# A change to a kernel

A Trainium2 kernel in raw Bass. Each change is traced through the code before it is run; then its result is given, and at the end why.

## The inputs

From the reference program:

~~~python
D_MODEL = 1024
BATCH = 1
SEQ = 1024
DEPTH = 1
HEAD_DIM = D_MODEL // 16
ATTN_HEADS = 6
ATTN_WIDTH = ATTN_HEADS * HEAD_DIM
ATTN_PATTERNS = ((128, 1), (512, 4), (2048, 16))
HEADS_PER_PATTERN = ATTN_HEADS // len(ATTN_PATTERNS)
CONV_GROUPS = 4
CONV_WIDTH = CONV_GROUPS * HEAD_DIM
CONV_TAPS = 31
LRU_HEADS = 6
LRU_WIDTH = LRU_HEADS * HEAD_DIM
LRU_CONV_TAPS = 4
LRU_C = 8.0
MIX_WIDTH = ATTN_WIDTH + CONV_WIDTH + LRU_WIDTH
D_FF = 4 * D_MODEL
RMS_EPS = 1e-6
LN_EPS = 1e-5
Q0 = 0
K0 = Q0 + ATTN_WIDTH
V0 = K0 + ATTN_WIDTH
CA0 = V0 + ATTN_WIDTH
CG0 = CA0 + CONV_WIDTH
LG0 = CG0 + CONV_WIDTH
LX0 = LG0 + LRU_WIDTH
IN_COLS = LX0 + LRU_WIDTH
DEPTH_2 = 2
N_META = 16
POOL_WIDTH = D_MODEL // 2
POOL_WINDOWS = (2, 4, 8, 16)
POOL_GROUPS = len(POOL_WINDOWS)
POOL_GROUP_DIM = POOL_WIDTH // POOL_GROUPS
N_HEADS = 8
QK_NOPE_DIM = 64
QK_ROPE_DIM = 32
QK_HEAD_DIM = QK_NOPE_DIM + QK_ROPE_DIM
V_HEAD_DIM = 64
MLA_WIDTH = N_HEADS * V_HEAD_DIM
KV_LORA_RANK = 256
def setup_inputs(seed=0):
    out = dict(first_inputs(seed))
    for name, value in second_inputs(seed + 1).items():
        if name != "x":
            out[name + "_2"] = value
    return out
def setup_inputs(seed=0):
    import zlib
    import numpy as np
    out = dict(_drawn_inputs(seed))
    spreads = {}
    factors = {'norm1_g': 5.015,
     'conv_dw_b': 4.877,
     'conv_ln_g': 7.251,
     'conv_ln_b': 8.0,
     'lru_ba': 8.0,
     'lru_bx': 8.0,
     'norm2_g': 3.235,
     'final_g': 2.85,
     'meta_tokens_2': 4.621,
     'norm_gain_2': 8.0,
     'pool_scale_2': 8.0,
     'q_a_norm_gain_2': 8.0,
     'kv_a_norm_gain_2': 8.0,
     'w_q_b_2': 2.707,
     'q_norm_gain_2': 8.0,
     'k_norm_gain_2': 8.0}
    for name, (base, spread) in spreads.items():
        noise = np.random.default_rng([zlib.crc32(name.encode()), seed]).standard_normal(out[name].shape)
        drawn = base * np.exp(spread * noise) if base else spread * noise
        out[name] = __import__('jax').numpy.asarray(drawn.astype(out[name].dtype))
    for name, factor in factors.items():
        out[name] = (out[name] * factor).astype(out[name].dtype)
    return out
~~~

## The kernel

This version passes the check below. Parts that the changes do not touch are left out, as marked.

~~~python
from contextlib import ExitStack
import numpy as np
import concourse.bass as bass
from concourse import mybir
F32 = mybir.dt.float32
F32R = mybir.dt.float32r
I32 = mybir.dt.int32
ALU = mybir.AluOpType
ACT = mybir.ActivationFunctionType
AX = mybir.AxisListType.X
P = 128
DM = 1024
KC = DM // P
T1 = 1024
META = 16
T2 = T1 + META
TP = 1044
TB = -(-TP // P)
LAYERS = 2
PIECES1 = (2, 512)
# ... lines 21 to 27 left out
EPS = 1e-6
# ... lines 29 to 32 left out
PATTERNS = ((128, 1), (512, 4), (2048, 16))
# ... lines 34 to 37 left out
MH, NOPE, ROPE, VD = 8, 64, 32, 64
# ... lines 39 to 53 left out
NPARAM = _columns()
CONST_COLS = dict(ident=0, ones=128, ones96=256, causal=384, after=512, invcnt=640, meta=704)
NCONST = 720
# ... lines 57 to 80 left out
class Count:
    def __init__(self, sem):
        self.sem, self.n, self.reg, self.per = sem, 0, None, 0
    def step(self, k=1):
        self.n += k
    def value(self, back=0):
        n = self.n - back
        return n if self.reg is None else self.reg * self.per + n
    def wait(self, eng, back=0):
        if self.reg is None and self.n - back <= 0:
            return
        eng.wait_ge(self.sem, self.value(back))
class Loop:
# ... lines 94 to 97 left out
    def end(self):
        for c, per in self.counts:
            assert c.n - c.start == per, (c.sem, c.n - c.start, per)
# ... lines 101 to 107 left out
def build(nc, xT, metaT, pos, params, consts, bands, lru_w, wstream, outT):
    with ExitStack() as ctx:
        def sem(name):
            return ctx.enter_context(nc.semaphore(name))
        start = -(-nc.sbuf_base // 64) * 64
        at = [start]
        def place(name, cols, dt=F32, offset=None):
            if offset is None:
                offset = at[0] = -(-at[0] // 32) * 32
                at[0] += 4 * cols
            return nc.alloc_sbuf_tensor_at(name, [P, cols], dt, offset=offset), offset
# ... lines 119 to 126 stand in the diff
        C_, _ = place("shape_consts", NCONST)
        V_, _ = place("params", NPARAM)
        S_, _ = place("small", 64)
        R_, r_at = place("work", NR * RW)
# ... lines 131 to 136 stand in the diff
        R, F, G = chunks(R_, NR, RW), chunks(F_, 8, RW), chunks(G_, 8, RW)
        ident, ones = C_[:, 0:128], C_[:, 128:256]
        ones96 = C_[:, 256:384]
        def param(name, i=0, rows=slice(0, P)):
# ... lines 141 to 143 left out
        QP = 3 * P
# ... lines 145 to 168 left out
        for pc in range(NQP):
            end = min(QP * (pc + 1), TP)
            for j in range(-(-end // P)):
                lo = max(QP * pc, P * j)
# ... lines 173 to 209 left out
        acc = ctx.enter_context(nc.psum_tensor("acc", [P, 2, 3, 512], F32))
        aux = ctx.enter_context(nc.psum_tensor("aux", [P, 2, 512], F32))
# ... lines 212 to 217 left out
        sems = {}
        for name in tuple(f"x_in{j}" for j in range(KC)) + tuple(f"reload{j}" for j in range(KC)) + (
# ... lines 220 to 231 left out
            "rs_k", "rs_q", "k_normed", "q_normed", "k_hi", "q_hi", "k_lo", "q_lo",
            "v_turned", "v_in",
            "rough_ready", "rough_max", "max_ready", "max_turned", "max_row",
            "s_ready", "p_in",
# ... lines 236 to 243 stand in the diff
        ):
            sems[name] = sem(name)
        block = ctx.enter_context(nc.Block())
# ... lines 247 to 255 stand in the diff
        def turns(i, b):
            return sum(TURNS[:2 * i + b + 1])
        SPILL_ORDER = (2, 4, 5, 6, 7, 0, 1, 3)
        SPILLED = (16 * KC, 16 * KC + 16)
        NORM_ORDER = {
            2: (("add", 0), ("norm", 0, 0, 4), ("add", 1), ("norm", 0, 4, 6), ("norm", 0, 6, 8), ("norm", 1, 0, 8)),
# ... lines 262 to 270 left out
        def cut(ap, pieces):
            n, w = pieces
            return ap[:, 0:n * w].rearrange("p (a b) -> p a b", a=n)
# ... lines 274 to 276 left out
        def _(sp):
# ... lines 278 to 294 left out
        def _(pool):
# ... lines 296 to 302 left out
            def split(n, s, landed, parts=4):
                pool.wait_ge(w_in[s], landed)
                if not isinstance(n, int) or n >= 2:
                    pool.wait_ge(sems["unit_done"], n - 1)
                nc.gpsimd.tensor_copy(Wh[:, s, :], Wraw[:, s, :]).then_inc(sems["w_hi_done"], 1)
                pool.wait_ge(sems["w_hi_done"], n + 1)
                low_parts(s, parts)
# ... lines 310 to 337 left out
        def _(pe):
# ... lines 339 to 378 left out
            def wide_two(pieces, arrive, ws, ahead=1):
                for s in range(2):
                    unit.step()
                    unit_hi.step()
                    take(s)
                for k in range(KC):
                    pe.wait_ge(arrive[0], arrive[1] + max(k + 1, ahead))
                    for s in range(2):
                        if k == 0:
                            pe.wait_ge(unit.sem, unit.value(1 - s))
                        ins = chunk_products(s, ws[s], 0, k, k, P, Ah, Al, pieces, k == 0, k == KC - 1)
                        if k == KC - 1:
                            ins.then_inc(sems["unit_done"], 1)
# ... lines 392 to 423 left out
            def await_low():
                pe.wait_ge(unit.sem, unit.value())
            def wide(s, ws, pieces, arrive=None, ks=range(KC), m=P):
                next_unit()
                matrix(s, ws, 0, ks, m, Ah, Al, pieces, arrive, sems["unit_done"])
            def sum_piece(p, cuts):
                a, b = own_columns(p, cuts)
                c["piece_total"].step()
                pe.wait_ge(sems["piece_total"], c["piece_total"].value())
                if p >= 2:
                    pe.wait_ge(sems["piece_scale"], c["piece_total"].value() - 2)
# ... lines 435 to 529 left out
            def norm_sum(s, pieces, squares):
                take(s)
                c["sum_ready"].step()
                pe.wait_ge(sems["sum_ready"], c["sum_ready"].value())
# ... lines 534 to 541 left out
            wide_two(PIECES1, (sems["a_ready"], a0), (0, 1))
# ... lines 543 to 548 left out
            for j in range(3):
                c["to_pe"].step()
                pe.wait_ge(sems["to_pe"], c["to_pe"].value())
                for s, col in ((0, 384), (1, 0)):
                    take(s)
                    for p in range(2):
                        ins = nc.tensor.matmul(acc[:, s, p, :], R[:, 17, col + 128 * j:col + 128 * j + 128],
                                               X[:, 4 + j, p * 512:p * 512 + 512], start=True, stop=True)
                    ins.then_inc(ready[s], 1)
                for s in range(2):
# ... lines 559 to 568 stand in the diff
                        ins = nc.tensor.transpose(aux[:, half, 128 * i:128 * i + 128],
                                                  R[:, 10 + 3 * g, 128 * t:128 * t + 128], ident)
                    ins.then_inc(sems["vt_ready"], 1)
            def pattern_scores(step, b):
# ... lines 573 to 579 stand in the diff
                    bank = acc[:, b, i // 2, 256 * (i % 2):256 * (i % 2) + 256]
                    has = (t > 0) if g == 0 else (t % 2 == 1)
                    if g < 2:
                        kt = t - 1 if has else t
                        nc.tensor.matmul(bank[:, 0:128], q[rows, 128 * t:128 * t + 128],
                                         k[rows, 128 * kt:128 * kt + 128], start=True, stop=True)
# ... lines 586 to 596 stand in the diff
                                                  PROBS[b][:, 256 * i + 128 * part:256 * i + 128 * part + 128], ident)
# ... lines 598 to 626 stand in the diff
                        ins = nc.tensor.matmul(acc[:, p, 2, :], ones, src[j][:, p * 512:p * 512 + 512],
                                               start=(j == 0), stop=(j == 1))
                ins.then_inc(sems["conv_summed"], 1)
            for b in range(2):
                free[b].wait(pe)
# ... lines 632 to 654 stand in the diff
            open_two((1, 0), PIECES1, CUTS1)
            def expand_group(first=False, last=False):
                for j in range(2 if first else 0, FG):
                    wide(j % 2, (j + 1) % 2, PIECES1)
# ... lines 659 to 685 left out
            for l in range(LAYERS):
# ... lines 687 to 691 left out
                if l == 0:
                    pe.wait_ge(sems["x1_total"], 1)
                    pe.wait_ge(sems["piece_scale"], c["piece_total"].value())
# ... lines 695 to 703 left out
                for j in range(4):
                    c["f_ready"].step()
                    pe.wait_ge(sems["f_ready"], c["f_ready"].value())
# ... lines 707 to 730 left out
                def key_value_part(g, pc):
# ... lines 732 to 738 left out
                    for t, j, wt, x in ((0, 0, Wh, Ah), (1, 0, Wh, Al), (0, 1, Wh, Ah), (1, 1, Wh, Al),
                                        (2, 0, Wl, Ah), (2, 1, Wl, Ah)):
                        if g == 0 and pc == 0 and t == 0:
                            pe.wait_ge(sems["a_ready"], a_count + j + 1)
# ... lines 743 to 749 left out
                def query_part(g, pc, part):
# ... lines 751 to 754 left out
                    for j in (2 * part, 2 * part + 1):
                        if g == 0 and pc == 0:
                            pe.wait_ge(sems["a_ready"], a_count + j + 3)
# ... lines 758 to 930 left out
                wide_led(PIECES2, (sems["a_ready"], a_count), (ws(), ws()))
# ... lines 932 to 941 left out
        def _(act):
# ... lines 943 to 948 left out
            def do(ins, name="act_step"):
                ins.then_inc(sems[name], 1)
                c[name].step()
            def after(name="act_step"):
                c[name].wait(act)
# ... lines 954 to 961 left out
            def copy(out, in_, scale=1.0):
                return nc.scalar.activation(out, in_, ACT.Copy, scale=scale)
            def log_and_exp():
                nc.scalar.preload_act_table_set("natural_log_exp_and_others")
            def square(src, j, slots, part=lambda t: t):
                if j > 2:
                    c["sq_free"].step()
                    act.wait_ge(sems["sq_free"], c["sq_free"].value())
                to = slots[0 if j == 0 else 1 + j % 2]
                do(nc.scalar.activation(part(to), src, ACT.Square), "sq_ready")
            def norm_scale(width, pieces, s, rs, dim, n):
                await_ready(s)
                release(nc.scalar.activation(cut(rs, pieces), acc_view(s, pieces), ACT.Ln,
                                             scale=1.0 / dim, bias=eps_col(1e-6, P)), s)
# ... lines 976 to 982 left out
            def norm_pieces(cuts, root=None):
# ... lines 984 to 993 left out
                for at, step in enumerate(NORM_ORDER[n]):
                    p = step[1]
                    cols, own = slice(cuts[p], cuts[p + 1]), slice(*own_columns(p, cuts))
                    if step[0] == "add":
                        for s in range(2):
# ... lines 999 to 1003 left out
                            do(nc.scalar.activation(sq[s][:, own], X[:, KC - 2 + s, cols], ACT.Square,
                                                    scale=1.0 if root is None else root(KC - 2 + s)),
                               "piece_squared")
                    else:
                        for j in range(step[2], step[3]):
                            c["piece_y"].step()
                            act.wait_ge(sems["piece_y"], c["piece_y"].value())
                            do(copy(Ah[:, j, own], y[j % 2][:, own]), "piece_hi")
                    if at in NORM_SCALE_AFTER[n]:
# ... lines 1013 to 1015 left out
                        act.wait_ge(sems["piece_summed"], c["piece_summed"].value())
                        do(nc.scalar.activation(R[:, 10, own], aux[:, p % 2, 0:cuts[p + 1] - cuts[p]], ACT.Ln,
                                                scale=1.0 / DM,
                                                bias=eps_col(EPS, P) if root is None else S_[:, 59:60]))
                        after()
                        do(nc.scalar.activation(R[:, 10, own], R[:, 10, own], ACT.Exp, scale=-0.5), "piece_scale")
            def eps_col(eps, rows):
                col = 60 if eps == 1e-6 else 61
                return S_[0:rows, col:col + 1]
# ... lines 1025 to 1029 left out
            act.wait_ge(sems["to_act"], c["to_act"].value())
# ... lines 1031 to 1038 left out
            def recurrent_gates(j):
                if j:
                    c["to_act"].step()
                    act.wait_ge(sems["to_act"], c["to_act"].value())
                await_ready(0)
                release(nc.scalar.activation(cut(X[:, 0, :], PIECES1), acc_view(0, PIECES1), ACT.Sigmoid,
                                             bias=param("lbx", j)), 0)
                await_ready(1)
                release(nc.scalar.activation(cut(X[:, 7, :], PIECES1), acc_view(1, PIECES1), ACT.Sigmoid,
                                             bias=param("lba", j)), 1)
                do(nc.scalar.activation(R[:, 5 + j, 0:T1], R[:, 5 + j, 0:T1], ACT.Gelu_apprx_tanh), "to_dve")
            def recurrent_decay():
                c["to_act"].step()
                act.wait_ge(sems["to_act"], c["to_act"].value())
                do(nc.scalar.activation(R[:, 18, 0:T1], X[:, 1, 0:T1], ACT.Exp, scale=-1.0))
                do(nc.scalar.activation(R[:, 2, 0:T1], X[:, 1, 0:T1], ACT.Tanh), "to_dve")
            def recurrent_root():
                c["to_act"].step()
                act.wait_ge(sems["to_act"], c["to_act"].value())
                do(nc.scalar.activation(R[:, 3, 0:T1], R[:, 2, 0:T1], ACT.Sqrt), "to_dve")
            for n, what in enumerate(z_order):
# ... lines 1060 to 1071 left out
                else:
# ... lines 1073 to 1077 left out
                    else:
                        u = 512 // d
                        to = slot.rearrange("p (r u) -> p u r", r=d)
# ... lines 1081 to 1091 left out
                        recurrent_gates(j)
                elif 0 <= j < 3:
                    recurrent_decay()
                if n == UNITS_Z - 2:
                    act.wait_ge(sems["lru_done"], 1)
# ... lines 1097 to 1124 stand in the diff
                rows = slice(64 * j, 64 * j + 64)
                d = PATTERNS[g][1]
                nat = R[rows, g, 0:T1]
                src = acc[rows, b, 2, :]
                if d == 1:
                    ins = copy(nat[:, 512 * b:512 * b + 512], src)
                else:
# ... lines 1132 to 1158 stand in the diff
                    log_and_exp()
# ... lines 1160 to 1171 stand in the diff
                unit.step()
                free[s].step()
                free[s].wait(act)
            act.dma_start(R[:, 13, META:T2].bitcast(I32), pos).then_inc(sems["pos_in"], 16)
            for j in range(KC - 2):
                updated(j % 2)
                square(X[:, j, META:T2], j, [t[:, 0:T1] for t in SQ])
                if j == 4:
                    c["to_act"].step()
                    act.wait_ge(sems["to_act"], c["to_act"].value())
# ... lines 1182 to 1184 left out
                    do(nc.scalar.activation(R[rot, 16, 0:TP], R[rot, 17, 0:TP], ACT.Sin,
                                            scale=param("sign", 0, rot)))
# ... lines 1187 to 1216 left out
            do(nc.scalar.activation(R[:, 17, 128:128 + META], aux[:, 1, 0:META], ACT.Ln, scale=1.0 / DM,
                                    bias=eps_col(EPS, P)), "aux_free1")
# ... lines 1219 to 1241 left out
            def by_signal(j):
                c["to_act"].step()
                act.wait_ge(sems["to_act"], c["to_act"].value())
            for l in range(LAYERS):
# ... lines 1246 to 1250 left out
                else:
# ... lines 1252 to 1255 left out
                    act.dma_start(spill_x, X_[:]).then_inc(sems["spilled"], 16)
                act.wait_ge(sems["t_spilled"], 16)
                def residual_scale():
                    act.wait_ge(sems["x1_summed"], 1)
                    for p in range(2):
                        do(nc.scalar.activation(R[:, 13, CUTS1[p]:CUTS1[p + 1]], aux[:, p, :], ACT.Ln,
                                                scale=1.0 / DM, bias=eps_col(EPS, P)), f"aux_free{p}")
# ... lines 1263 to 1298 left out
                act.dma_start(spill_m, X_[:]).then_inc(sems["m_spilled"], 16)
                for j in range(8):
                    await_unit(j % 2)
                    part = lambda t: cut(t, PIECES2)
# ... lines 1303 to 1461 left out
        def _(dve):
# ... lines 1463 to 1469 left out
            def do(ins, name="dve_step"):
                ins.then_inc(sems[name], 1)
                c[name].step()
                c[name].wait(dve)
# ... lines 1474 to 1482 left out
            def from_act():
                c["to_dve"].step()
                dve.wait_ge(sems["to_dve"], c["to_dve"].value())
            def split(src, hi, lo, name):
                do(vec.tensor_copy(hi, src))
                do(vec.tensor_tensor(lo, src, hi.bitcast(F32), ALU.subtract), name)
            def norm_pieces(cuts, gain, down=False):
# ... lines 1490 to 1492 left out
                for step in NORM_ORDER[n]:
                    p = step[1]
                    cols, own = slice(cuts[p], cuts[p + 1]), slice(*own_columns(p, cuts))
                    if step[0] == "add":
                        for s in range(2):
                            x = X[:, KC - 2 + s, cols]
                            if p < n - 1:
                                c["piece_done"].step()
                                dve.wait_ge(sems["piece_done"], c["piece_done"].value())
# ... lines 1502 to 1507 left out
                        for s in range(2):
                            c["piece_squared"].step()
                            dve.wait_ge(sems["piece_squared"], c["piece_squared"].value())
# ... lines 1511 to 1513 left out
                    def low(j):
                        c["piece_hi"].step()
                        dve.wait_ge(sems["piece_hi"], c["piece_hi"].value())
                        do(vec.tensor_tensor(Al[:, j, own], y[j % 2][:, own], Ah[:, j, own].bitcast(F32),
                                             ALU.subtract), "piece_lo")
                    if step[2] == 0:
                        c["piece_scale"].step()
                        dve.wait_ge(sems["piece_scale"], c["piece_scale"].value())
# ... lines 1522 to 1527 left out
            def add_square(j, n, slots, cols, last="sum_ready"):
# ... lines 1529 to 1531 left out
                dve.wait_ge(sems["sq_ready"], c["sq_ready"].value())
# ... lines 1533 to 1535 left out
            def normalise(n, src, gain, rs, y, width):
                c["rs_ready"].step()
                dve.wait_ge(sems["rs_ready"], c["rs_ready"].value())
# ... lines 1539 to 1588 left out
            full = slice(0, T1)
            conv_taps(0, 15)
            taps = 15
            for j in range(3):
# ... lines 1593 to 1595 left out
                do(vec.tensor_scalar(X[:, 1, full], X[:, 7, full], S_[:, 9 + j:10 + j], None, ALU.mult), "to_act")
# ... lines 1597 to 1609 left out
                do(vec.tensor_tensor(X[:, 0, full], X[:, 0, full], R[:, 3, full], ALU.mult))
                do(vec.tensor_tensor_scan(X[:, 1, full], R[:, 18, full], X[:, 0, full], 0.0, ALU.mult, ALU.add))
                do(vec.tensor_tensor(R[:, 5 + j, full], R[:, 5 + j, full], X[:, 1, full], ALU.mult),
                   "to_act" if j < 2 else "lru_done")
            conv_taps(taps, 2 * CONV_TAPS)
            do(vec.tensor_copy(S_[:, 40:41], S_[:, 60:61]), "conv_done")
# ... lines 1616 to 1621 stand in the diff
                lo = 0 if g < 2 else 128
                dve.wait_ge(sems["sc_ready"], 2 * step + b + 1)
                if step:
                    dve.wait_ge(sems["pt_ready"], turns(step - 1, b))
                pb = PROBS[b].rearrange("p (i k) -> p i k", k=256)
# ... lines 1627 to 1629 left out
                do(vec.scalar_tensor_tensor(pb[:, :, lo:256], sc[:, :, lo:256], HD ** -0.5, band,
                                            ALU.mult, ALU.add), "sc_free")
                if g == 0 and b == 0:
                    do(vec.memset(pb[:, 0:1, 0:128], NEG))
                if g == 1:
# ... lines 1635 to 1714 stand in the diff
                do(vec.tensor_tensor(x, acc_view(s, pieces), x, ALU.add), f"free{s}")
            ang, k, sn, cs = R[:, 14, 0:TP], R[:, 13, 0:TP], R[:, 17, 0:TP], R[:, 16, 0:TP]
            magic, pi = 12582912.0, 3.1415925
            c1, c2 = 6.28125, 2029 / 2 ** 20
# ... lines 1719 to 1736 left out
                do(vec.tensor_scalar(cs, ang, pi, -pi, ALU.min, ALU.max), "to_act")
# ... lines 1738 to 1803 left out
            for l in range(LAYERS):
# ... lines 1805 to 1821 left out
                for g in range(4):
# ... lines 1823 to 1827 left out
                    for k in range(g + 1):
                        first += 2 ** k
                        to = bufs[k % 2]
# ... lines 1831 to 1913 left out
                do(vec.tensor_copy(S_[:, 40:41], S_[:, 60:61]), "to_act")
# ... lines 1915 to 2028 left out
                do(vec.tensor_copy(S_[:, 40:41], S_[:, 60:61]), "to_act")
                for j in range(2, 4):
                    split(X[:, j, :], Fy[0][:, j, wide], Fy[1][:, j, wide], "f_ready")
                do(vec.tensor_copy(S_[:, 40:41], S_[:, 60:61]), "to_act")
# ... lines 2033 to 2042 left out
                    do(vec.tensor_tensor(y, y, X[:, j, :], ALU.add), "to_act")
# ... lines 2044 to 2136 left out
    for name, src in (("cdb", "conv_dw_b"), ("clg", "conv_ln_g"), ("clb", "conv_ln_b"), ("lcb", "lru_conv_b"),
                      ("lba", "lru_ba"), ("lbx", "lru_bx"), ("lam", "lru_lambda"), ("norm2", "norm2_g")):
# ... lines 2139 to 2150 left out
    half = ROPE // 2
# ... lines 2152 to 2189 left out
~~~

## The check

Each version is built for the chip and then run in the instruction-level simulator with its race detector on. The run must end, and the outputs must be finite and agree with the reference within bounds. A version can fail by a data race, a semaphore race, a deadlock, NaN or inf, wrong values, a read of memory that it has not written, or a refusal by the build. The simulator fills memory that was never written with NaN and refuses most reads of bytes that still belong to an earlier tile.

## Change 1, to the kernel above

~~~diff
--- before.py
+++ after.py
@@ -119,8 +119,8 @@
         def chunks(t, n, w):
             return t[:].rearrange("p (c t) -> p c t", c=n)
         X_, _ = place("residual", KC * TP)
-        Ah_, _ = place("act_hi", KC * TP, F32R)
-        Al_, _ = place("act_lo", KC * TP, F32R)
+        Ah_, ah_at = place("act_hi", KC * TP, F32R)
+        Al_, al_at = place("act_lo", KC * TP, F32R)
         Wraw_, _ = place("w_raw", 2 * UW)
         Wh_, _ = place("w_hi", 2 * UW, F32R)
         Wl_, _ = place("w_lo", 2 * UW, F32R)
@@ -131,6 +131,7 @@
         U_, _ = place("head_out", 384)
         F_, _ = place("ff_split", 8 * RW, F32R, offset=r_at)
         G_, _ = place("pool_split", 8 * RW, F32R, offset=r_at + 4 * 8 * RW)
+        Y_ = tuple(place(f"spare{i}", 3 * TP, offset=o + 4 * 5 * TP)[0] for i, o in enumerate((ah_at, al_at)))
         assert at[0] <= nc.sbuf_usable_end, (at[0], nc.sbuf_usable_end)
         X, Ah, Al = chunks(X_, KC, TP), chunks(Ah_, KC, TP), chunks(Al_, KC, TP)
         Wraw, Wh, Wl = chunks(Wraw_, 2, UW), chunks(Wh_, 2, UW), chunks(Wl_, 2, UW)
@@ -236,8 +237,8 @@
             "piece_done", "piece_free", "piece_squared", "piece_total", "piece_summed", "piece_scale",
             "piece_y", "piece_hi", "piece_lo",
             "lru_done", "conv_done", "conv_summed", "conv_centred", "conv_squared", "conv_variance", "conv_rs",
-            "conv_normed", "conv_gate", "vt_ready", "vt_copied", "sc_ready", "sc_free", "sc_max", "sc_exp", "pr_ready",
-            "pt_ready", "pt_copied", "av_ready", "av_copied", "dg_ready", "lse_ready", "lse_taken",
+            "conv_normed", "conv_gate", "vt_ready", "vt_copied", "sc_ready", "sc_free", "sc_max", "sc_exp", "mx_ready", "max_taken",
+            "pt_ready", "pt_copied", "av_ready", "av_copied", "sum_taken", "weights_due", "weights_ready",
             "gain_squared", "gain_root", "meta_squared", "meta_summed", "meta_scale", "weighed", "plain",
             "weighed_free", "plain_free", "x1_squared", "x1_total", "x1_summed", "x1_scale", "x1_done",
             "pv_done", "pv_ready0", "pv_ready1", "inv_ready", "inv_used", "av_free0", "av_free1",
@@ -247,9 +248,10 @@
         SQ = (R[:, 8, :], R[:, 9, :], R[:, 12, :])
         SQL = ((R[:, 6, :], R[:, 3, :], R[:, 2, :]), (R[:, 7, :], R[:, 1, :], R[:, 0, :]))
         PATTERN_STEPS = 2 * len(PATTERNS)
-        PROBS = (X[:, 1, 0:1024], X[:, 4, 0:1024])
-        def turned(step):
-            return (R[:, 1, :] if step < 2 else X[:, 3, :])[:, 0:1024]
+        PROBS = (X[:, 4, 0:1024], X[:, 5, 0:1024])
+        TURNED = tuple(t[:, 2 * TP:2 * TP + 1024] for t in Y_)
+        VT = tuple(t[:, 0:1536].rearrange("p (t c) -> p t c", c=192) for t in Y_ + (X_,))
+        assert 1536 <= 2 * TP
         def parts_of(g):
             return (0, 1) if g < 2 else (1,)
         TURNS = [len(parts_of(i // 2)) for i in range(PATTERN_STEPS) for b in range(2)]
@@ -559,10 +561,9 @@
                     wide(s, s, PIECES1)
             for n in range(Z_BEFORE + 6, UNITS_Z):
                 wide(n % 2, n % 2, PIECES1)
-            Vt, DG = X[:, 0, :], X[:, 5, :]
             def turn_pattern_values(g):
                 if g:
-                    pe.wait_ge(sems["pt_copied"], turns(2 * g - 1, 1))
+                    pe.wait_ge(sems["vt_copied"], 2 * g)
                 for half in range(2):
                     for i in range(4):
                         t = 4 * half + i
@@ -573,7 +574,7 @@
                 g, j = divmod(step, 2)
                 rows = slice(64 * j, 64 * j + 64)
                 if step:
-                    pe.wait_ge(sems["sc_free"], 2 * (step - 1) + b + 1)
+                    pe.wait_ge(sems["max_taken"], 2 * (step - 1) + b + 1)
                 q, k = R[:, 8 + 3 * g, :], R[:, 9 + 3 * g, :]
                 for i in range(4):
                     t = 4 * b + i
@@ -586,11 +587,19 @@
                     ins = nc.tensor.matmul(bank[:, 128:256], q[rows, 128 * t:128 * t + 128],
                                            k[rows, 128 * t:128 * t + 128], start=True, stop=True)
                 ins.then_inc(sems["sc_ready"], 1)
+            def spread_maxima(step, b):
+                pe.wait_ge(sems["sc_max"], 2 * step + b + 1)
+                for i in range(4):
+                    ins = nc.tensor.matmul(acc[0:64, b, 0, 128 * i:128 * i + 128],
+                                           S_[:, 16 + 4 * b + i:17 + 4 * b + i].to_broadcast([P, 64]), ident,
+                                           start=True, stop=True)
+                ins.then_inc(sems["mx_ready"], 1)
             def turn_probabilities(step, b):
-                pe.wait_ge(sems["pr_ready"], 2 * step + b + 1)
-                pe.wait_ge(sems["vt_copied"], 2 * (step // 2) + 2)
+                pe.wait_ge(sems["sc_exp"], 2 * step + b + 1)
                 if step or b:
                     pe.wait_ge(sems["pt_copied"], turns(step, b) - TURNS[2 * step + b])
+                else:
+                    pe.wait_ge(sems["vt_copied"], 6)
                 for part in parts_of(step // 2):
                     for i in range(4):
                         ins = nc.tensor.transpose(aux[:, part, 128 * i:128 * i + 128],
@@ -598,29 +607,23 @@
                     ins.then_inc(sems["pt_ready"], 1)
             def pattern_values(step, b):
                 g, j = divmod(step, 2)
-                PT = turned(step)
                 pe.wait_ge(sems["pt_copied"], turns(step, b))
                 if step:
                     pe.wait_ge(sems["av_copied"], 2 * (step - 1) + b + 1)
-                    pe.wait_ge(sems["lse_taken"], 2 * (step - 1) + b + 1)
+                    pe.wait_ge(sems["sum_taken"], 2 * (step - 1) + b + 1)
                 else:
                     pe.wait_ge(sems["conv_variance"], 1)
                 for i in range(4):
                     t = 4 * b + i
                     has = g < 2
                     kt = (t - 1 if ((t > 0) if g == 0 else (t % 2 == 1)) else t)
-                    out = acc[64 * j:64 * j + 64, b, 2, 128 * i:128 * i + 128]
+                    out = acc[:, b, 2, 128 * i:128 * i + 128]
                     if has:
-                        nc.tensor.matmul(out, Vt[:, 128 * kt + 64 * j:128 * kt + 64 * j + 64],
-                                         PT[:, 128 * i:128 * i + 128], start=True, stop=False)
-                    ins = nc.tensor.matmul(out, Vt[:, 128 * t + 64 * j:128 * t + 64 * j + 64],
-                                           PT[:, 512 + 128 * i:512 + 128 * i + 128], start=not has, stop=True)
+                        nc.tensor.matmul(out, VT[g][:, kt, 64 * j:64 * j + 128],
+                                         TURNED[b][:, 128 * i:128 * i + 128], start=True, stop=False)
+                    ins = nc.tensor.matmul(out, VT[g][:, t, 64 * j:64 * j + 128],
+                                           TURNED[b][:, 512 + 128 * i:512 + 128 * i + 128], start=not has, stop=True)
                 ins.then_inc(sems["av_ready"], 1)
-            def spread_lse(step, b):
-                o = 64 * (1 - step % 2)
-                pe.wait_ge(sems["dg_ready"], 2 * step + b + 1)
-                nc.tensor.matmul(acc[o:o + 64, b, 2, :], ones[:, 0:64], DG[:, 512 * b:512 * b + 512], start=True,
-                                 stop=True).then_inc(sems["lse_ready"], 1)
             def conv_sum(src):
                 for j in range(2):
                     for p in range(2):
@@ -632,23 +635,31 @@
             turn_pattern_values(0)
             for b in range(2):
                 pattern_scores(0, b)
+            for g in (1, 2):
+                turn_pattern_values(g)
             pe.wait_ge(sems["conv_done"], 1)
             conv_sum((X[:, 2, :], X[:, 3, :]))
+            spread_maxima(0, 0)
             for step in range(PATTERN_STEPS):
-                for b in range(2):
-                    turn_probabilities(step, b)
-                    if step + 1 < PATTERN_STEPS:
-                        pattern_scores(step + 1, b)
-                    if step == 0 and b == 0:
-                        pe.wait_ge(sems["conv_squared"], 2)
-                        conv_sum((R[:, 17, :], R[:, 18, :]))
-                    pattern_values(step, b)
-                    spread_lse(step, b)
-                if step % 2 and step + 1 < PATTERN_STEPS:
-                    turn_pattern_values(step // 2 + 1)
+                more = step + 1 < PATTERN_STEPS
+                turn_probabilities(step, 0)
+                spread_maxima(step, 1)
+                if more:
+                    pattern_scores(step + 1, 0)
+                if step == 0:
+                    pe.wait_ge(sems["conv_squared"], 2)
+                    conv_sum((R[:, 17, :], R[:, 18, :]))
+                pattern_values(step, 0)
+                turn_probabilities(step, 1)
+                if more:
+                    pattern_scores(step + 1, 1)
+                pattern_values(step, 1)
+                if more:
+                    spread_maxima(step + 1, 0)
+            pe.wait_ge(sems["max_taken"], 2 * PATTERN_STEPS)
+            wide_two(PIECES1, (sems["a_ready"], 8), (1, 0), 5)
             pe.wait_ge(sems["av_copied"], 2 * PATTERN_STEPS)
-            pe.wait_ge(sems["lse_taken"], 2 * PATTERN_STEPS)
-            wide_two(PIECES1, (sems["a_ready"], 8), (1, 0), 5)
+            pe.wait_ge(sems["sum_taken"], 2 * PATTERN_STEPS)
             for j in range(2, KC - 2):
                 wide(j % 2, (j + 1) % 2, PIECES1)
             close_two((1, 0), PIECES1, CUTS1)
@@ -1097,28 +1108,25 @@
                     act.dma_start(X_[:, 6 * TP:6 * TP + 6 * 256], bands).then_inc(sems["bands_in"], 16)
             log_and_exp()
             def copy_pattern_values(g):
-                if g:
-                    act.wait_ge(sems["av_ready"], 4 * g)
                 for half in range(2):
                     act.wait_ge(sems["vt_ready"], 2 * g + half + 1)
-                    do(copy(X[:, 0, 512 * half:512 * half + 512], aux[:, half, :]), "vt_copied")
+                    to = VT[g][:, 4 * half:4 * half + 4, :].rearrange("p t (x c) -> p t x c", c=64)[:, :, 0:3:2, :]
+                    do(copy(to, aux[:, half, :].rearrange("p (t x c) -> p t x c", x=2, c=64)), "vt_copied")
             def pattern_exponents(step, b):
                 act.wait_ge(sems["sc_max"], 2 * step + b + 1)
                 lo, hi = (0, 256) if step < 4 else (128, 256)
                 for i in range(4):
-                    do(nc.scalar.activation(PROBS[b][:, 256 * i + lo:256 * i + hi],
-                                            PROBS[b][:, 256 * i + lo:256 * i + hi], ACT.Exp,
-                                            bias=S_[:, 16 + 4 * b + i:17 + 4 * b + i],
-                                            accum_out=S_[:, 24 + 4 * b + i:25 + 4 * b + i]))
-                after()
-                do(nc.scalar.activation(S_[:, 32 + 4 * b:36 + 4 * b], S_[:, 24 + 4 * b:28 + 4 * b], ACT.Ln), "sc_exp")
+                    ins = nc.scalar.activation(PROBS[b][:, 256 * i + lo:256 * i + hi],
+                                               PROBS[b][:, 256 * i + lo:256 * i + hi], ACT.Exp,
+                                               bias=S_[:, 16 + 4 * b + i:17 + 4 * b + i])
+                    do(ins, "act_step" if i < 3 else "sc_exp")
             def copy_turned(step, b):
-                if step or b:
-                    act.wait_ge(sems["av_ready"], 2 * step + b)
+                if step:
+                    act.wait_ge(sems["av_ready"], 2 * (step - 1) + b + 1)
                 for part in parts_of(step // 2):
                     c["pt_ready"].step()
                     act.wait_ge(sems["pt_ready"], c["pt_ready"].value())
-                    do(copy(turned(step)[:, 512 * part:512 * part + 512], aux[:, part, :]), "pt_copied")
+                    do(copy(TURNED[b][:, 512 * part:512 * part + 512], aux[:, part, :]), "pt_copied")
             def copy_pattern_out(step, b):
                 g, j = divmod(step, 2)
                 act.wait_ge(sems["av_ready"], 2 * step + b + 1)
@@ -1132,27 +1140,33 @@
                     ins = copy(nat.rearrange("p (u r) -> p r u", r=d)[:, b * d // 2:(b + 1) * d // 2, :],
                                src.rearrange("p (r u) -> p r u", r=d // 2))
                 do(ins, "av_copied")
-            copy_pattern_values(0)
+            for g in range(3):
+                copy_pattern_values(g)
             for b in range(2):
                 pattern_exponents(0, b)
             for j in range(2):
-                act.wait_ge(sems["conv_centred"], j + 1)
+                act.wait_ge(sems["conv_centred"], 2 * j + 2)
                 do(nc.scalar.activation(R[:, 17 + j, 0:T1], X[:, 2 + j, 0:T1], ACT.Square), "conv_squared")
             for step in range(PATTERN_STEPS):
-                for b in range(2):
-                    copy_turned(step, b)
-                    if step == 0 and b == 0:
-                        act.wait_ge(sems["conv_summed"], 2)
-                        do(nc.scalar.activation(cut(R[:, 4, :], PIECES1), acc[:, :, 2, :], ACT.Ln, scale=1.0 / 256,
-                                                bias=eps_col(1e-5, P)), "conv_variance")
-                        act.wait_ge(sems["conv_variance"], 1)
-                        do(nc.scalar.activation(R[:, 4, 0:T1], R[:, 4, 0:T1], ACT.Exp, scale=-0.5), "conv_rs")
-                    if step + 1 < PATTERN_STEPS:
+                more = step + 1 < PATTERN_STEPS
+                copy_turned(step, 0)
+                if step == 0:
+                    act.wait_ge(sems["conv_summed"], 2)
+                    do(nc.scalar.activation(cut(R[:, 4, :], PIECES1), acc[:, :, 2, :], ACT.Ln, scale=1.0 / 256,
+                                            bias=eps_col(1e-5, P)), "conv_variance")
+                    act.wait_ge(sems["conv_variance"], 1)
+                    do(nc.scalar.activation(R[:, 4, 0:T1], R[:, 4, 0:T1], ACT.Exp, scale=-0.5), "conv_rs")
+                copy_pattern_out(step, 0)
+                copy_turned(step, 1)
+                if more:
+                    for b in range(2):
                         pattern_exponents(step + 1, b)
-                    copy_pattern_out(step, b)
-                if step % 2 and step + 1 < PATTERN_STEPS:
-                    copy_pattern_values(step // 2 + 1)
-                if step == 0:
+                else:
+                    act.wait_ge(sems["weights_due"], 1)
+                    for g in range(3):
+                        do(nc.scalar.activation(R[:, 3 + g, 0:T1], R[:, 3 + g, 0:T1], ACT.Exp), "weights_ready")
+                copy_pattern_out(step, 1)
+                if step == 1:
                     for j in range(2):
                         act.wait_ge(sems["conv_normed"], j + 1)
                         do(nc.scalar.activation(R[:, 17 + j, 0:T1], X[:, 2 + j, 0:T1], ACT.Sigmoid), "conv_gate")
@@ -1160,12 +1174,7 @@
             c["to_act"].step()
             act.wait_ge(sems["to_act"], c["to_act"].value())
             act.dma_start(X[:, :, META:T2], xT.rearrange("(c p) t -> p c t", p=P)).then_inc(sems["xre_in"], 16)
-            for g in range(3):
-                ins = nc.scalar.activation(R[:, 3 + g, 0:T1], R[:, 3 + g, 0:T1], ACT.Exp)
-                do(ins, "to_dve" if g == 2 else "act_step")
-            c["to_act"].step()
-            act.wait_ge(sems["to_act"], c["to_act"].value())
-            do(nc.scalar.activation(R[:, 6, 0:T1], R[:, 6, 0:T1], ACT.Ln))
+            do(nc.scalar.activation(R[:, 6, 0:T1], R[:, 10, 0:T1], ACT.Ln))
             after()
             do(nc.scalar.activation(R[:, 6, 0:T1], R[:, 6, 0:T1], ACT.Exp, scale=-1.0), "to_dve")
             def updated(s):
@@ -1616,6 +1625,7 @@
             for n in range(Z_BEFORE + 6, UNITS_Z):
                 unit.step()
                 free[n % 2].step()
+            dve.wait_ge(unit.sem, unit.value())
             dve.wait_ge(sems["bands_in"], 16)
             def pattern_maxima(step, b):
                 g = step // 2
@@ -1635,80 +1645,94 @@
                     do(vec.memset(PROBS[b].rearrange("p (a x) -> p a x", x=512)[:, :, 0:128], NEG))
                 do(vec.tensor_reduce(S_[:, 16 + 4 * b:20 + 4 * b], pb[:, :, lo:256], AX, ALU.max,
                                      negate=True), "sc_max")
-            def pattern_weights(step, b):
-                lo = 0 if step < 4 else 128
-                dve.wait_ge(sems["sc_exp"], 2 * step + b + 1)
-                pb = PROBS[b].rearrange("p (i k) -> p i k", k=256)[:, :, lo:256]
-                do(vec.reciprocal(S_[:, 44 + 4 * b:48 + 4 * b], S_[:, 24 + 4 * b:28 + 4 * b]))
-                rl = S_[:, 44 + 4 * b:48 + 4 * b].unsqueeze(2).to_broadcast([P, 4, 256 - lo])
-                do(vec.tensor_tensor(pb, pb, rl, ALU.mult), "pr_ready")
-                lse = S_[:, 32 + 4 * b:36 + 4 * b]
-                do(vec.tensor_tensor(lse, lse, S_[:, 16 + 4 * b:20 + 4 * b], ALU.subtract))
-                do(vec.tensor_tensor(X[:, 5, 512 * b:512 * b + 512].rearrange("p (i q) -> p i q", q=P),
-                                     ident.unsqueeze(1).to_broadcast([P, 4, P]),
-                                     lse.unsqueeze(2).to_broadcast([P, 4, P]), ALU.mult), "dg_ready")
-            def take_lse(step, b):
+            def in_order(step, to, src):
+                d = PATTERNS[step // 2][1]
+                if d == 1:
+                    return vec.tensor_copy(to[0], src)
+                return vec.tensor_copy(to[1].rearrange("p (u r) -> p r u", r=d)[:, to[2] * d // 2:(to[2] + 1) * d // 2, :],
+                                       src.rearrange("p (r u) -> p r u", r=d // 2))
+            def take_maxima(step, b):
                 g, j = divmod(step, 2)
-                dve.wait_ge(sems["lse_ready"], 2 * step + b + 1)
-                d = PATTERNS[g][1]
-                nat = R[64 * j:64 * j + 64, 3 + g, full]
-                src = acc[64 * (1 - j):64 * (1 - j) + 64, b, 2, :]
-                if d == 1:
-                    ins = vec.tensor_copy(nat[:, 512 * b:512 * b + 512], src)
-                else:
-                    ins = vec.tensor_copy(nat.rearrange("p (u r) -> p r u", r=d)[:, b * d // 2:(b + 1) * d // 2, :],
-                                          src.rearrange("p (r u) -> p r u", r=d // 2))
-                do(ins, "lse_taken")
+                dve.wait_ge(sems["mx_ready"], 2 * step + b + 1)
+                to = R[64 * j:64 * j + 64, 3 + g, full]
+                do(in_order(step, (to[:, 512 * b:512 * b + 512], to, b), acc[0:64, b, 0, :]), "max_taken")
+            def take_sums(step, b):
+                g, j = divmod(step, 2)
+                dve.wait_ge(sems["av_ready"], 2 * step + b + 1)
+                to = R[64 * j:64 * j + 64, 10 + 3 * g, full]
+                do(in_order(step, (to[:, 512 * b:512 * b + 512], to, b),
+                            acc[64 * (1 - j):64 * (1 - j) + 64, b, 2, :]), "sum_taken")
             def conv_norm():
                 dve.wait_ge(sems["conv_rs"], 1)
                 for j in range(2):
                     y = X[:, 2 + j, full]
                     do(vec.scalar_tensor_tensor(y, y, param("clg", j), R[:, 4, full], ALU.mult, ALU.mult))
                     do(vec.tensor_scalar(y, y, param("clb", j), None, ALU.add), "conv_normed")
-            def conv_out():
-                for j in range(2):
-                    y = X[:, 2 + j, full]
-                    dve.wait_ge(sems["conv_gate"], j + 1)
-                    do(vec.tensor_tensor(y, y, R[:, 17 + j, full], ALU.mult))
-                    split(y, Ah[:, 3 + j, full], Al[:, 3 + j, full], "a_ready")
-            def recurrent_out():
-                for j in range(3):
-                    split(R[:, 5 + j, full], Ah[:, j, full], Al[:, j, full], "a_ready")
+            def conv_out(j):
+                y = X[:, 2 + j, full]
+                dve.wait_ge(sems["conv_gate"], j + 1)
+                do(vec.tensor_tensor(y, y, R[:, 17 + j, full], ALU.mult))
+                split(y, Ah[:, 3 + j, full], Al[:, 3 + j, full], "a_ready")
+            def recurrent_out(j):
+                split(R[:, 5 + j, full], Ah[:, j, full], Al[:, j, full], "a_ready")
+            top = R[:, 6, full]
+            def pattern_weights():
+                do(vec.tensor_tensor(top, R[:, 3, full], R[:, 4, full], ALU.min))
+                do(vec.tensor_tensor(top, top, R[:, 5, full], ALU.min))
+                for g in range(3):
+                    do(vec.tensor_tensor(R[:, 3 + g, full], top, R[:, 3 + g, full], ALU.subtract),
+                       "weights_due" if g == 2 else "dve_step")
+            def weigh(t, g):
+                do(vec.tensor_tensor(R[:, t, full], R[:, t, full], R[:, 3 + g, full], ALU.mult))
+            for g in range(3):
+                do(vec.memset(VT[g][:, :, 64:128], 1.0))
             for b in range(2):
                 pattern_maxima(0, b)
             dve.wait_ge(sems["conv_summed"], 1)
             for j in range(2):
-                do(vec.scalar_tensor_tensor(cut(X[:, 2 + j, :], PIECES1), acc[:, :, 2, :], -1.0 / 256,
-                                            cut(X[:, 2 + j, :], PIECES1), ALU.mult, ALU.add), "conv_centred")
+                for p in range(2):
+                    y = X[:, 2 + j, 512 * p:512 * p + 512]
+                    do(vec.scalar_tensor_tensor(y, acc[:, p, 2, :], -1.0 / 256, y, ALU.mult, ALU.add), "conv_centred")
+            for b in range(2):
+                take_maxima(0, b)
             for s in range(2):
                 dve.wait_ge(free[s].sem, free[s].value())
             for step in range(PATTERN_STEPS):
-                for b in range(2):
-                    pattern_weights(step, b)
-                for b in range(2):
-                    if step + 1 < PATTERN_STEPS:
+                more = step + 1 < PATTERN_STEPS
+                if more:
+                    for b in range(2):
                         pattern_maxima(step + 1, b)
-                    take_lse(step, b)
+                    take_maxima(step + 1, 0)
+                take_sums(step, 0)
+                if more:
+                    take_maxima(step + 1, 1)
+                    take_sums(step, 1)
                 if step == 0:
                     conv_norm()
                 if step == 1:
-                    conv_out()
+                    recurrent_out(0)
+                    recurrent_out(1)
                 if step == 2:
-                    recurrent_out()
+                    conv_out(0)
+                    recurrent_out(2)
+                if step == 3:
+                    conv_out(1)
+                if step == 4:
+                    pattern_weights()
+            dve.wait_ge(sems["weights_ready"], 3)
+            dve.wait_ge(sems["av_copied"], 2 * PATTERN_STEPS - 4)
+            for g in range(2):
+                weigh(10 + 3 * g, g)
+                weigh(g, g)
+            do(vec.tensor_tensor(R[:, 10, full], R[:, 10, full], R[:, 13, full], ALU.add))
+            take_sums(PATTERN_STEPS - 1, 1)
+            weigh(16, 2)
+            do(vec.tensor_tensor(R[:, 10, full], R[:, 10, full], R[:, 16, full], ALU.add), "to_act")
             dve.wait_ge(sems["av_copied"], 2 * PATTERN_STEPS)
-            top = R[:, 6, full]
-            do(vec.tensor_tensor(top, R[:, 3, full], R[:, 4, full], ALU.max))
-            do(vec.tensor_tensor(top, top, R[:, 5, full], ALU.max))
-            for g in range(3):
-                do(vec.tensor_tensor(R[:, 3 + g, full], R[:, 3 + g, full], top, ALU.subtract),
-                   "to_act" if g == 2 else "dve_step")
-            from_act()
-            do(vec.tensor_tensor(top, R[:, 3, full], R[:, 4, full], ALU.add))
-            do(vec.tensor_tensor(top, top, R[:, 5, full], ALU.add), "to_act")
+            weigh(2, 2)
             from_act()
             for g in range(3):
-                do(vec.tensor_tensor(R[:, 3 + g, full], R[:, 3 + g, full], top, ALU.mult))
-                do(vec.tensor_tensor(R[:, g, full], R[:, g, full], R[:, 3 + g, full], ALU.mult))
+                do(vec.tensor_tensor(R[:, g, full], R[:, g, full], top, ALU.mult))
                 split(R[:, g, full], Ah[:, 5 + g, full], Al[:, 5 + g, full], "a_ready")
             def add_to_residual(j, s, pieces, c0, width):
                 x = X[:, j, c0:c0 + width].rearrange("p (a b) -> p a b", a=pieces[0])
~~~

### Trace

**1. Hunks in order.**
- `Y_`: two F32 aliases over chunks 5 to 7 of `Ah_` and `Al_`.
- Semaphores: `pr_ready`, `dg_ready`, `lse_ready`, `lse_taken` go. `mx_ready`, `max_taken`, `sum_taken`, `weights_due`, `weights_ready` come.
- `PROBS` moves to X chunks 4 and 5. `TURNED` takes chunk 7 of Ah/Al. `VT` takes 1536 columns of each spare and of `X_`.
- PE: all three value turns come early. `spread_maxima` writes `acc[0:64, b, 0]`. Value matmuls are 128 wide with a ones block. `spread_lse` is removed, and the waits before `wide_two` are reordered.
- ACT: new VT copies, exponents without accumulation, late weight exponentials, and one `to_act` wait fewer.
- DVE: wait on `unit.sem`, memsets of ones, `take_maxima`, `take_sums`, `pattern_weights`, `weigh`, and reordered splits.

**2. Address map.** TP = 1044. A spare starts 20880 bytes into Ah/Al, which is chunk 5. VT uses spare columns 0 to 1535, inside chunks 5 and 6. TURNED starts at 2088, exactly chunk 7, and holds 1024 columns. `VT[2]` covers X chunk 0 and 492 columns of chunk 1. PROBS is chunks 4 and 5, conv values are 2 and 3, and bands run from chunk 6 to column 491 of chunk 7. These live ranges are disjoint. The offset is a multiple of 16 bytes but not necessarily of 32. The Trainium skill asks only for element alignment, so F32 is legal. No new SBUF space is claimed.

**3. Are Ah/Al free when overlaid?** DVE executes `dve.wait_ge(unit.sem, unit.value())` before the ones memsets, so the counted projections have finished reading. ACT's copies wait on `vt_ready`, from PE transposes issued after those projections; the skill states that PE matmuls complete in program order. For X, ACT has waited on `lru_done`, and DVE's own recurrent work precedes its memset. The memset columns 64:128 do not meet ACT's 0:64 and 128:192. The ones reach PE through DVE's later `sc_max`, which `spread_maxima` awaits. Does anything in the unseen `conv_taps` hold X1? The recurrent loop uses X0, X1 and X7 as temporaries while convolution taps remain, so they cannot hold convolution input across that work; its body is left out.

**4. Early value turns.** Group 1 waits for `vt_copied` 2 and group 2 for 4, so both aux banks have been evacuated. ACT copies all three groups consecutively without needing DVE. The first probability turn waits for 6. R10, R13 and R16 were available because PE waited for both `free[b]` counts before these turns. The copy target `[P,4,2,64]` selects blocks 0 and 2 of each 192-column row, matching the source shape. This closes.

**5. Maxima arithmetic and banks.** `spread_maxima` multiplies a broadcast `[P,64]` stationary by `ident`, giving query q's negative maximum in every output row. Output is 64 by 512 FP32, one bank. Does it overwrite live scores? No: it waits on `sc_max`, after DVE read scores into PROBS. The next scores for b wait on `max_taken`. Can DVE overwrite `S_` while ACT uses it as bias? For step 1, b 0, `pattern_maxima` waits for `pt_ready` 2; PE issued that turn only after `sc_exp` 1. The same chain holds for b 1 with 4 and 2. ACT increments `sc_exp` on its fourth activation, and the skill makes ACT's queue strict FIFO. FIFO alone does not state completion order, but the earlier code handed three weight exponentials to DVE on the last one's increment and passed.

**6. First trips, looking for a cycle.**
- DVE gives `sc_max` 1 and 2, centres conv after `conv_summed` 1, then awaits `mx_ready` 1 and 2.
- PE spreads (0,0), turns (0,0) after ACT's `sc_exp` 1, then spreads (0,1). Both need only work already issued.
- Scores (1,0) need `max_taken` 1. The second `conv_sum` needs `conv_squared` 2. ACT waits on `conv_centred` 2 and 4, and DVE emits exactly four.
- Values (0,0) need `pt_copied` 2 and `conv_variance`. ACT supplies both before waiting for `av_ready` 1.
- Turn (0,1), scores (1,1), values (0,1), then spread (1,0) follow. DVE's `maxima(1,1)` needs `sc_ready` 4, before spread (1,0), so order agrees.
- `take_maxima(1,1)` needs `mx_ready` 4: PE's step 1 turn needs `sc_exp` 3, which ACT issues after `copy_turned(0,1)`. No cycle.

**7. Middle trip and buffer reuse.** At step 2, values (2,0) wait for `av_copied` 3 and `sum_taken` 3. ACT supplied the former in step 1; DVE's step-1 loop supplies the latter before step-2 work. `copy_turned(2,0)` waits for `av_ready` 3, so the prior reader of `TURNED[0]` is done. ACT's step-1 end waits on `conv_normed`, already emitted by DVE step 0; DVE's `conv_out(0)` is at step 2. Does concurrent evacuation collide? ACT reads rows 64j and DVE rows 64(1-j) of bank (b,2). These are different quadrants, which the skill measures as safe.

**8. R aliases.** Maxima land in R3 to R5. R4 served convolution, but its first maxima write is in DVE's step 1, after `conv_norm`. R5 receives maxima in step 3, after `recurrent_out(0)` in step 1. R6 becomes `top` after `recurrent_out(1)`. Sums overwrite V slots R10, R13 and R16 only after every value transpose, which precedes the first `av_ready`.

**9. Last trip and numerics.** Scores at step 4 are the last ones emitted for step 5. DVE obtains maxima counts 11 and 12, then `pattern_weights`. The stored values are negative maxima, so minimum minus each gives m_g minus the greatest m, at most zero. ACT's final weights wait for that before the last output copy. PE can finish value (5,1) without those weights: `copy_turned(5,1)` precedes the wait. For j=0, VT supplies V then ones; for j=1, ones then V. Thus outputs and sums are in the rows read. Each output and its sum get the same weight; `Exp(-Ln(R10))` gives the reciprocal of the total. This matches the removed log-sum form algebraically.

**10. Tail handoffs.** DVE's new tail emits one `to_act` and consumes one `to_dve`; ACT does the reverse, so the removed pair balances. The X reload follows `to_act`, after `av_ready` 12 and the final conv reads. R13 is consumed before that signal, so the later position DMA into it is ordered. Splits into chunks 5 to 7 wait for `av_copied` 12, after PE's VT/TURNED reads. `wide_two` waits for `max_taken` 12 and five early splits before reading chunks 0 to 4, so their changed order is harmless. Its two banks per half do not include bank 2.
X chunk 0's end columns are newly overwritten, but bands already crossed chunk 6's same columns in the passing kernel; any later special treatment is not visible.

**11. Weighing.** No race, count error, missing producer or cycle appears. The riskiest new access is VT/TURNED over Ah/Al; `dve.wait_ge(unit.sem, unit.value())` and ACT's waits on `vt_ready` close its start and `av_copied` 12 its end. Remaining uncertainty is the omitted producers and any undocumented 32-byte allocator requirement. The forecast is a pass.

Verdict before the run: it passes the check (chance of passing: 86 in 100).

### Result

The version was refused by the build.

~~~text
AssertionError: SBUF tensor spare0_62 offset=70800 not aligned to 32
  line 2211, in kernel: build(nc, *args, out.ap())
  line 134, in build: Y_ = tuple(place(f"spare{i}", 3 * TP, offset=o + 4 * 5 * TP)[0] for i, o in enumerate((ah_at, al_at)))
  line 134, in <genexpr>: Y_ = tuple(place(f"spare{i}", 3 * TP, offset=o + 4 * 5 * TP)[0] for i, o in enumerate((ah_at, al_at)))
  line 118, in place: return nc.alloc_sbuf_tensor_at(name, [P, cols], dt, offset=offset), offset
~~~

## Trying a fix

The build refuses `spare0_62` at `offset=70800`, which is not a multiple of 32. `place` rounds only when it picks the offset itself; an explicit one goes unchanged to `nc.alloc_sbuf_tensor_at`. The new `Y_` line asks for `o + 4 * 5 * TP`. With `TP = 1044` the added distance is 20880 bytes, which leaves 16 modulo 32. So `ah_at` is 49920, itself aligned, and 70800 leaves 16. `al_at` lies 33408 bytes further, a multiple of 32, so `spare1` would be refused too. This repair moves both bases to a 32-byte boundary and stays in chunks 5 to 7. Starting 16 bytes later and declaring four F32 columns fewer does so; starting earlier would enter chunk 4, and a larger `TP` would change every buffer. The printed offsets of `F_` and `G_` add no such remainder.

~~~diff
--- before.py
+++ after.py
@@ -132,5 +132,5 @@
         F_, _ = place("ff_split", 8 * RW, F32R, offset=r_at)
         G_, _ = place("pool_split", 8 * RW, F32R, offset=r_at + 4 * 8 * RW)
-        Y_ = tuple(place(f"spare{i}", 3 * TP, offset=o + 4 * 5 * TP)[0] for i, o in enumerate((ah_at, al_at)))
+        Y_ = tuple(place(f"spare{i}", 3 * TP - 4, offset=o + 4 * (5 * TP + 4))[0] for i, o in enumerate((ah_at, al_at)))
         assert at[0] <= nc.sbuf_usable_end, (at[0], nc.sbuf_usable_end)
         X, Ah, Al = chunks(X_, KC, TP), chunks(Ah_, KC, TP), chunks(Al_, KC, TP)
~~~

The added distance becomes 20896 bytes, a multiple of 32, for both spares. Each has 3128 columns and ends exactly with its parent. `VT` needs 1536 and `TURNED` ends at column 3112, so both fit and stay disjoint; `TURNED` begins four columns into chunk 7. No count or wait changes, and no space is added. The main risk is a second fault in the large schedule change, which the build refusal kept from running. Chance of passing: 80 in 100.

The patched version passed the check.

The pass confirms that the 32-byte start was the refused build's fault, and no second fault showed; the patched version was not run on a chip. The patch cures the fault: both spares really move, nothing of the change is given up, and only the four first columns of chunk 5 leave each alias. The cause's "would change every buffer" is too wide: `shape_consts`, `small` and `head_out` are not sized by `TP`.

## Why change 1 failed

The deciding rule is the allocator's, and it comes from the build message: an SBUF tensor placed as `place` does, through `nc.alloc_sbuf_tensor_at` with only an offset given, must start on a 32-byte boundary. The skill's alignment rule concerns operand starts and element size, which is another matter. Before the change, the rounding in `place` protected every automatic offset, and the explicit ones printed were `r_at` and `r_at` plus a multiple of 32.

On a chip. The build refuses this version, so no program exists and nothing reaches a chip.

The trace in hindsight. Step 2 went wrong: "The offset is a multiple of 16 bytes but not necessarily of 32 ... The Trainium skill asks only for element alignment, so F32 is legal." It applied a rule about operand starts to an allocation and left the remainder unfinished.

The printed code pointed to the rule through the `-(-at[0] // 32) * 32` in `place`, which the explicit aliases of the passing kernel respect. The new line is the only explicit offset printed that breaks the pattern.

Step 11 named "any undocumented 32-byte allocator requirement" and still forecast a pass, so the place was found and the arithmetic was not carried through. The semaphore counts of steps 6, 7 and 10 could not be tested by the refused build; the patched version keeps them unchanged and passed.

To carry over. When a change places an SBUF alias at an explicit offset inside another tensor, reduce that offset modulo the boundary to which the kernel's own allocation helper rounds (32 bytes here). Element alignment of operands does not settle whether the allocation is accepted.
